# A change to a kernel

A Trainium2 kernel in raw Bass. Each change is traced through the code before it is run; then its result is given, and at the end why.

## The inputs

From the reference program:

~~~python
D_MODEL = 2048
BATCH = 1
SEQ = 512
DEPTH = 2
DEC_BATCH = 8
DEC_SEQ = 4
PAST_LEN = 4096
PAGE_SIZE = 128
N_MIXERS = 2
N_RWKV = (DEPTH + 1) // 2
N_HGRN = DEPTH // 2
RWKV_HEAD = 64
RWKV_HEADS = D_MODEL // RWKV_HEAD
RWKV_DECAY_LORA = max(32, int(round(1.8 * D_MODEL ** 0.5 / 32)) * 32)
RWKV_AAA_LORA = max(32, int(round(1.8 * D_MODEL ** 0.5 / 32)) * 32)
RWKV_MV_LORA = max(32, int(round(1.3 * D_MODEL ** 0.5 / 32)) * 32)
RWKV_GN_EPS = 1e-5 * RWKV_HEAD
N_SHIFT_MIX = 6
HGRN_EXPAND = 128
HGRN_HEADS = D_MODEL // HGRN_EXPAND
HGRN_DK = HGRN_EXPAND
HGRN_DV = D_MODEL // HGRN_HEADS
HGRN_CHUNK = 64
NORM_EPS = 1e-6
GATE_FLOOR = 1e-30
kernel_name = 'hybrid_rwkv7_hgrn2_decode_step'
_drawn_inputs = setup_inputs
def setup_inputs(seed: int = 0) -> dict:
    key = jax.random.key(seed)
    ks = jax.random.split(key, 32)
    f32 = jnp.float32
    D = D_MODEL
    nrm = lambda kk, shape, s: s * jax.random.normal(kk, shape, f32)
    return {
        'x_prompt': nrm(ks[0], (BATCH, SEQ, D), 1.0),
        'x_sample': nrm(ks[1], (DEC_BATCH, DEC_SEQ, D), 1.0),
        'state_rwkv_shift': nrm(ks[2], (N_RWKV, DEC_BATCH, D), 1.0),
        'state_rwkv_wkv': nrm(ks[3], (N_RWKV, DEC_BATCH, RWKV_HEADS, RWKV_HEAD, RWKV_HEAD), 0.5),
        'state_hgrn': nrm(ks[4], (N_HGRN, DEC_BATCH, HGRN_HEADS, HGRN_DK, HGRN_DV), 0.5),
        'norm_pre': 1.0 + nrm(ks[5], (DEPTH, D), 0.02),
        'norm_post': 1.0 + nrm(ks[6], (DEPTH, D), 0.02),
        'rwkv_mu': jax.random.uniform(ks[7], (N_RWKV, N_SHIFT_MIX, D), f32),
        'rwkv_w_in': nrm(ks[8], (N_RWKV, 4, D, D), D ** -0.5),
        'rwkv_w0': jax.random.uniform(ks[9], (N_RWKV, D), f32, -4.0, 1.0),
        'rwkv_w1': nrm(ks[10], (N_RWKV, D, RWKV_DECAY_LORA), D ** -0.5),
        'rwkv_w2': nrm(ks[11], (N_RWKV, RWKV_DECAY_LORA, D), 0.1 * RWKV_DECAY_LORA ** -0.5),
        'rwkv_a0': nrm(ks[12], (N_RWKV, D), 0.1),
        'rwkv_a1': nrm(ks[13], (N_RWKV, D, RWKV_AAA_LORA), D ** -0.5),
        'rwkv_a2': nrm(ks[14], (N_RWKV, RWKV_AAA_LORA, D), RWKV_AAA_LORA ** -0.5),
        'rwkv_v0': nrm(ks[15], (N_RWKV - 1, D), 0.1),
        'rwkv_v1': nrm(ks[16], (N_RWKV - 1, D, RWKV_MV_LORA), D ** -0.5),
        'rwkv_v2': nrm(ks[17], (N_RWKV - 1, RWKV_MV_LORA, D), RWKV_MV_LORA ** -0.5),
        'rwkv_k_k': 0.85 + nrm(ks[18], (N_RWKV, D), 0.05),
        'rwkv_k_a': 1.0 + nrm(ks[19], (N_RWKV, D), 0.05),
        'rwkv_r_k': nrm(ks[20], (N_RWKV, RWKV_HEADS, RWKV_HEAD), 0.1),
        'rwkv_ln_w': 1.0 + nrm(ks[21], (N_RWKV, D), 0.02),
        'rwkv_ln_b': nrm(ks[22], (N_RWKV, D), 0.01),
        'rwkv_w_o': nrm(ks[23], (N_RWKV, D, D), D ** -0.5),
        'hgrn_w_in': nrm(ks[24], (N_HGRN, D, 4 * D), D ** -0.5),
        'hgrn_lb_logits': nrm(ks[25], (N_HGRN, HGRN_HEADS * HGRN_DK), 0.5),
        'hgrn_norm_w': 1.0 + nrm(ks[26], (N_HGRN, HGRN_DV), 0.02),
        'hgrn_w_o': nrm(ks[27], (N_HGRN, D, D), D ** -0.5),
    }
def setup_inputs(seed=0):
    import zlib
    import numpy as np
    out = dict(_drawn_inputs(seed))
    spreads = {}
    factors = {'norm_post': 2.768,
     'rwkv_w1': 7.069,
     'rwkv_w2': 7.203,
     'rwkv_ln_w': 3.422,
     'rwkv_ln_b': 6.774,
     'hgrn_norm_w': 5.279}
    for name, (base, spread) in spreads.items():
        noise = np.random.default_rng([zlib.crc32(name.encode()), seed]).standard_normal(out[name].shape)
        drawn = base * np.exp(spread * noise) if base else spread * noise
        out[name] = __import__('jax').numpy.asarray(drawn.astype(out[name].dtype))
    for name, factor in factors.items():
        out[name] = (out[name] * factor).astype(out[name].dtype)
    return out
~~~

## The kernel

This version passes the check below. Parts that the changes do not touch are left out, as marked.

~~~python
from collections import namedtuple
from contextlib import ExitStack
import numpy as np
import concourse.bass as bass
from concourse import mybir
ALU = mybir.AluOpType
ACT = mybir.ActivationFunctionType
F32 = mybir.dt.float32
F32R = mybir.dt.float32r
P = 128
D = 2048
KT = D // P
# ... lines 13 to 15 left out
T = SEQ + SMP
# ... lines 17 to 83 left out
def rwkv(nc, keep, d):
    with ExitStack() as ctx:
        R = Region(nc, ctx, "w")
        params, eps = keep.params, keep.eps
        HP = 1 + SEQ + NB * (DS + 1)
        lora, raw, w_hi, w_lo, o = keep.lora, keep.raw, keep.w_hi, keep.w_lo, keep.o
# ... lines 90 to 100 left out
        hn, nxt = area.sb("h", [P, KT, HP]), area.sb("nxt", [P, KT, T])
        x = nxt
        over = Area(nc, "e", area.at)
        mix = [rstd, area.sb("mix1", [P, T])]
# ... lines 105 to 126 left out
        MT, Mak, Mrb, TiT, Ti, X = (early.sb(n, [P, SEQ]) for n in ("MT", "Mak", "Mrb", "TiT", "Ti", "X"))
        Btok, Ktok, Atok, Vtok = (early.sb(n, [P, SEQ]) for n in ("Btok", "Ktok", "Atok", "Vtok"))
        at_b = early.sb("at_b", [P, NB * (C + DS)])
        bds, kds = early.sb("bds", [P, C]), early.sb("kds", [P, C])
        Ms, toks = early.sb("Ms", [P, 4 * C]), early.sb("toks", [P, 3 * C])
        assert early.at <= nc.sbuf_usable_end
        zs = later.sb("zt", [P, T])
        ybuf, yc, ysq, rs = (later.sb(n, [P, T]) for n in ("ybuf", "yc", "ysq", "rs"))
        Mrk, R0, U0, TA, G, S, rhoE = (later.sb(n, [P, SEQ]) for n in ("Mrk", "R0", "U0", "TA", "G", "S", "rhoE"))
        Rs = later.sb("Rs", [P, HD])
        Us = [later.sb(f"Us{b}", [P, HD]) for b in range(2)]
        Um, Vm, Sd = (later.sb(n, [P, NB, HD]) for n in ("Um", "Vm", "Sd"))
        assert later.at <= early_at
        pair = [R.ps(f"pair{b}", [P, 2, 512]) for b in range(4)]
# ... lines 141 to 147 stand in the diff
                   "raw_in0 raw_in1 raw_hi raw_lo tile_ready evac stored0 stored1")
        s = R.sems("const_in r_in k_in0 k_in1 v_in z_in w2w_in w2a_in S0_in zeroed "
                   "ss_mm ksq ssm lnk rn lora_w lora_a sgw sga scan csx Wi We Wp W kf k2 rk bonus_mm bv kkn bb rho "
                   "at bt kt at_b bds kds "
                   "r0ta_mm r0 ta u0_mm u0 g_mm g wh_mm rhoe_mm rhoe chain_mm state y_mm y_ev eyed "
                   "strict_mm MT tit0 ti x_mm X yt_mm tit mak "
                   "incl_mm mrb mrk bk_mm btok ktok av_mm atok vtok "
                   "sm_mm sMs stoks sR_mm sR sMU_mm sU sy_mm sy Vm Um Sd sd_mm snew "
                   "mean_mm ysq yc var_mm lnv rs yn yb yz "
                   "wp_out ws_out o_in o_hi o_lo", "c")
        k_in = [s.k_in0, s.k_in1]
        X_AT = (0, 4, 8, 12, 14, 16)
        x_in = {X_AT[m]: sem for m, sem in enumerate((p.x_in0, p.x_in1, p.x_in2, p.x_in3, p.x_in4))}
        LAG = 6
        raw_in, stored, w1_in = [p.raw_in0, p.raw_in1], [p.stored0, p.stored1], [p.w1_in0, p.w1_in1]
        NPRJ = 4
        NT = NPRJ * KT
        NLORA = 2 * KT
        LORA_AT = {slot: range(4 * (slot - 2), 4 * slot - 4) for slot in range(2, 10)}
# ... lines 167 to 173 left out
        def groups(t, kt=None):
# ... lines 175 to 179 left out
        def rows(hh):
            return slice(HD * hh, HD * hh + HD)
        def q32(g):
            return slice(HC * g, HC * g + HC)
        def cut(t, c):
            return t[:, c * C:(c + 1) * C]
        def by_chunk(t, c0=0):
            return t[:, c0 * C:SEQ].rearrange("p (c t) -> p c t", t=C)
        def each(mask, c0=0):
            return mask[:, :].unsqueeze(1).broadcast_to([P, NCH - c0, C])
        @block.sync
        def _(sp):
            sp.dma_start(ones[:, :], keep.const("ones")).then_inc(p.ones_in, 16)
            for k0, k1 in zip(X_AT, X_AT[1:]):
# ... lines 194 to 202 stand in the diff
                sp.dma_start(rt[:, :], d.rkvz[0][j]).then_inc(s.r_in, 16)
            def load_v(j):
                sp.dma_start(vt[:, :], d.rkvz[2][j]).then_inc(s.v_in, 16)
            def load_w2w(j):
                sp.dma_start(w2[:, 0, :], d.w2[0][j]).then_inc(s.w2w_in, 16)
            def load_w2a(j):
                sp.dma_start(w2[:, 1, :], d.w2[1][j]).then_inc(s.w2a_in, 16)
            def load_state(j):
                sp.dma_start(S0[:, :, :], d.wkv[j]).then_inc(s.S0_in, 16)
            def first_pair(n):
                if n == 51:
                    sp.wait_ge(p.last_ready, 2)
                    sp.dma_start(d.last, last[:, :, :]).then_inc(p.last_out, 16)
                    sp.wait_ge(p.x_hi_ready, NT)
                    sp.wait_ge(p.x_lo_ready, NT)
# ... lines 218 to 227 left out
                elif n == 56:
                    sp.wait_ge(s.lora_w, 1)
                    load_w2w(1)
                elif n == 57:
                    sp.wait_ge(s.lora_a, 1)
                    load_w2a(1)
                elif n == 58:
# ... lines 235 to 238 left out
                elif n == 59:
# ... lines 240 to 242 left out
                elif n == 62:
                    sp.wait_ge(s.lora_w, 2)
                    load_w2w(2)
            for n in range(2, NT):
# ... lines 247 to 250 left out
                sp.dma_start(raw[n % 2][:, :], d.w_in[n]).then_inc(raw_in[n % 2], 16)
                first_pair(n)
                for i in LORA_AT.get(n - 3, ()):
# ... lines 254 to 261 left out
            sp.wait_ge(p.tile_ready, NT)
            for i in range(KT):
# ... lines 264 to 266 left out
                if i == KT - 3:
                    sp.wait_ge(p.raw_hi, NT)
                    sp.wait_ge(p.raw_lo, NT)
                    for b in range(2):
                        sp.dma_start(raw[b][:, :], d.rwkv_wo[b]).then_inc(s.o_in, 16)
# ... lines 272 to 294 left out
                    sp.wait_ge(s.bv, j + 1)
                    sp.wait_ge(s.av_mm, j + 1)
                    sp.wait_ge(s.sm_mm, j + 1)
                    load_v(h)
                if h + 1 < KT:
                    sp.wait_ge(s.lora_w, h + 1)
                    load_w2w(h + 1)
                if i >= 0:
                    sp.wait_ge(s.state, NCH * (i + 1))
                    sp.dma_start(d.wkv_p[i], cut(S, NCH - 1)).then_inc(s.wp_out, 16)
            for sem in (s.wp_out, s.ws_out):
                sp.wait_ge(sem, 16 * KT)
        def level_ps(j):
            return l_ps if j else c1_ps
# ... lines 309 to 319 stand in the diff
                pe.wait_ge(p.lora_mix, 2 * i + 2)
                pe.wait_ge(w1_in[i % 2], 16 * (i // 2 + 1))
                if i == 0:
                    pe.wait_ge(p.rstd_ready, 1)
                for a in range(2):
                    mm = pe.matmul(pair[2 + n][0:LORA, a, 0:TH], w1[i % 2][:, :],
                                   mix[i % 2][:, a * TH:(a + 1) * TH], start=(kt == 0), stop=(kt == KT - 1))
                mm.then_inc(p.lora_used, 1)
            def over_halves(lhsT, rhs):
                for a in range(2):
                    mm = pe.matmul(q[:, a, 0:TH], lhsT, rhs[:, a * TH:(a + 1) * TH], start=True, stop=True)
                return mm
            def quarter(out, o_half, lhsT, rhs, i_half, start=True, stop=True):
                return pe.matmul(out[rows(o_half)], lhsT[rows(i_half)], rhs[rows(i_half)], start=start, stop=stop,
# ... lines 334 to 359 left out
            def rank_a(j):
                pe.wait_ge(s.w2a_in, 16 * (j + 1))
                pe.wait_ge(s.sgw, j + 1)
                over_halves(w2[:, 1, :], lora[1]).then_inc(s.lora_a, 1)
# ... lines 364 to 493 left out
                over_halves(k.center[:, :], ybuf).then_inc(s.mean_mm, 1)
            def variance(i):
                pe.wait_ge(s.ysq, i + 1)
                pe.wait_ge(s.yc, i + 1)
                over_halves(k.bones[:, :], ysq).then_inc(s.var_mm, 1)
            def first_pair(n, kt):
                if (n, kt) == (51, 2):
                    pe.wait_ge(s.const_in, 16)
                    pe.wait_ge(p.lora_out, 2)
                    square_sum(0)
                elif (n, kt) == (51, 9):
                    rank_w(0)
                elif (n, kt) == (52, 8):
# ... lines 507 to 517 stand in the diff
                elif (n, kt) == (56, 6):
                    square_sum(1)
                elif (n, kt) == (56, 13):
                    rank_w(1)
                elif 57 <= n < 57 + NL and kt == 3:
                    level_x(0, n - 56)
                elif 57 <= n < 57 + NL and kt == 9:
                    level_yt(0, n - 56)
                elif (n, kt) == (63, 4):
                    pe.wait_ge(p.evac, 63)
# ... lines 528 to 533 stand in the diff
                    pe.wait_ge(p.raw_lo, n + 1)
                    if n == 2:
                        pe.wait_ge(p.rstd_ready, 1)
                pe.wait_ge(p.x_hi_ready, kt + 1)
                pe.wait_ge(p.x_lo_ready, kt + 1)
                mm = dense_kt(pe, pair[(0, 1, 3)[n]], w_hi[n], w_lo[n], x_hi, x_lo, kt)
                if kt == KT - 1:
                    mm.then_inc(p.tile_ready, 1)
            for kt in range(3):
                first_three(0, kt)
            for kt in range(3):
                first_three(1, kt)
            for kt in range(3, KT):
                first_three(0, kt)
# ... lines 548 to 552 left out
            for n in range(3, NT):
# ... lines 554 to 557 left out
                steps = dict(zip((7, 10, 13, 15), LORA_AT.get(n - 1, ())))
                for kt in range(KT):
                    if n % KT == 0:
                        pe.wait_ge(p.x_hi_ready, n + kt + 1)
                        pe.wait_ge(p.x_lo_ready, n + kt + 1)
                    mm = dense_kt(pe, pair[b], w_hi[b], w_lo[b], x_hi, x_lo, kt)
                    if kt == KT - 1:
                        mm.then_inc(p.tile_ready, 1)
                    elif n % KT == KT - 1 and n != NT - 1:
                        mm.then_inc(p.kt_used, 1)
                    if kt in steps:
                        lora_step(steps[kt])
                    first_pair(n, kt)
            pe.wait_ge(p.evac, NT)
# ... lines 572 to 578 stand in the diff
                    first_right(i)
                    sample_step(i, 1)
                    sample_step(i, 2)
                    g_and_value_y(i)
                    u_and_value_state(i)
                if front:
                    bonus(j)
                if back:
                    rho_rest(i)
                    u_state(i)
                    sample_states(i)
                    chain(i, 1)
                if front:
                    strict(j)
                if back:
                    chain(i, 2)
                if ahead:
# ... lines 596 to 599 left out
                if front:
# ... lines 601 to 607 left out
                if front:
# ... lines 609 to 612 left out
                if front:
# ... lines 614 to 619 left out
                if front:
# ... lines 621 to 624 left out
                if front:
# ... lines 626 to 629 left out
                if front:
# ... lines 631 to 634 left out
                if front:
                    level_x(j, 4)
                    inclusive(j)
                    level_yt(j, 4)
                if ahead:
                    rank_w(h)
                if back:
                    chain(i, 7)
                if front:
                    level_x(j, 5)
                    sample_right(j)
                    level_yt(j, 5)
        @block.scalar
        def _(act):
            for kt in range(0, KT, 2):
# ... lines 650 to 657 stand in the diff
                act.wait_ge(raw_in[n % 2], 16 * (n // 2 + 1))
                if n >= 3:
                    act.wait_ge(p.tile_ready, n - 1)
                act.copy(w_hi[2 if n == 2 else n % 2][:, :], raw[n % 2][:, :]).then_inc(p.raw_hi, 1)
            def own_sequence(dst, kt, n, sem):
                act.activation(dst[:, 0:SEQ], now(hn, kt), ACT.Copy, scale=omu[:, kt, n:n + 1]).then_inc(sem, 1)
            def own_part(dst, kt, n, sem):
                own_sequence(dst, kt, n, sem)
                act.activation(fours(dst[:, SEQ:T]), groups(hn, kt)[:, :, 1:], ACT.Copy, scale=omu[:, kt, n:n + 1]
                               ).then_inc(sem, 1)
            def evacuate(n):
                func = ACT.Silu if n // KT == NPRJ - 1 else ACT.Copy
                act.wait_ge(p.tile_ready, n + 1)
                act.wait_ge(stored[n % 2], 16 * (n // 2))
                act.activation(halves(stage[n % 2][:, :]), pair[3 if n == 2 else n % 2][:, :, 0:TH], func).then_inc(p.evac, 1)
                act.wait_ge(p.evac, n + 1)
                act.dma_start(d.rkvz[n // KT][n % KT], stage[n % 2][:, :]).then_inc(stored[n % 2], 16)
            def gate_w(j):
                act.wait_ge(s.lora_w, j + 1)
                if j:
                    act.wait_ge(s.at, j)
                act.activation(halves(csx[:, :]), q[:, :, 0:TH], ACT.Sigmoid, bias=par(params, "w0", j)).then_inc(s.sgw, 1)
# ... lines 680 to 686 left out
            def key_square(h):
                act.wait_ge(k_in[h % 2], 16 * (h // 2 + 1))
                act.activation(ksq[:, :], kt_[h % 2][:, :], ACT.Square, scale=par(params, "k_k", h)).then_inc(s.ksq, 1)
# ... lines 690 to 715 left out
            def first_pair(n):
                if n == 50:
                    act.wait_ge(p.x_lo_ready, NT)
                    key_square(0)
                elif n == 51:
                    key_root(0)
                elif n == 52:
                    gate_w(0)
                elif n == 53:
                    gate_a(0)
                    decay_before(0)
                elif n == 54:
                    key_square(1)
                    act.wait_ge(s.const_in, 16)
                    decay_after(0)
                elif n == 55:
                    b_and_k_tokens(0)
                    a_and_v_tokens(0)
# ... lines 734 to 762 stand in the diff
                        act.activation(halves(lora[m][:, :]), pair[2 + m][0:LORA, :, 0:TH], func).then_inc(p.lora_out, 1)
                first_pair(n + 1)
                nx = n // KT + 1
                for kt in NEXT_AT.get(n, ()):
                    act.wait_ge(p.x_lo_ready, KT * (nx - 1) + kt + 1)
                    act.wait_ge(p.x_hi_ready, KT * (nx - 1) + kt + 1)
                    own_part(nxt[:, kt, :], kt, nx, p.nxt_u)
                if n % KT == KT - 2 and n != NT - 2:
                    for kt in range(KT):
                        act.wait_ge(p.nxt_ready, 2 * (KT * (nx - 1) + kt + 1))
                        if kt < KT - 1:
                            act.wait_ge(p.kt_used, (KT - 1) * (nx - 1) + kt + 1)
                        else:
                            act.wait_ge(p.tile_ready, n + 2)
                        act.copy(x_hi[:, kt, :], nxt[:, kt, :]).then_inc(p.x_hi_ready, 1)
            act.wait_ge(p.tile_ready, NT)
# ... lines 779 to 785 stand in the diff
                    for b in range(2):
                        act.copy(w_hi[b][:, :], raw[b][:, :]).then_inc(s.o_hi, 1)
                if back:
                    act.wait_ge(s.sR_mm, i + 1)
                    act.copy(Rs[:, :], cut(m_ps, 0)).then_inc(s.sR, 1)
                if front:
                    gate_a(j)
                if back:
                    act.wait_ge(s.r0ta_mm, i + 1)
                    act.copy(TA[:, C:], c1_ps[:, C:]).then_inc(s.ta, 1)
                    act.copy(R0[:, :], c0_ps[:, :]).then_inc(s.r0, 1)
                if front:
                    decay_before(j)
                if back:
                    act.wait_ge(s.u0_mm, i + 1)
                    act.copy(U0[:, :], c0_ps[:, :]).then_inc(s.u0, 1)
                if ahead:
                    key_square(h)
                if front:
# ... lines 805 to 808 left out
                if ahead:
                    key_root(h)
                if front:
# ... lines 812 to 815 left out
                if front:
                    a_and_v_tokens(j)
                if back:
                    act.wait_ge(s.mean_mm, i + 1)
                    act.activation(halves(ysq[:, :]), q[:, :, 0:TH], ACT.Square).then_inc(s.ysq, 1)
                    if i:
                        act.wait_ge(s.yz, i)
                    act.copy(halves(yc[:, :]), q[:, :, 0:TH]).then_inc(s.yc, 1)
                    act.wait_ge(s.var_mm, i + 1)
                    act.activation(halves(rs[:, :]), q[:, :, 0:TH], ACT.Ln, scale=1.0 / HD, bias=eps[:, 1:2]
                                   ).then_inc(s.lnv, 1)
                if front:
                    sample_tokens(j)
                if back:
                    act.wait_ge(s.lnv, i + 1)
                    act.activation(rs[:, :], rs[:, :], ACT.Exp, scale=-0.5).then_inc(s.rs, 1)
        @block.gpsimd
# ... lines 833 to 839 stand in the diff
            for t in (at_b, bds, kds):
                pool.memset(t[:, :], 0.0).then_inc(s.zeroed, 1)
            pool.wait_ge(s.const_in, 16)
            pool.wait_ge(p.tile_ready, NT)
            seq = k.seq[:, :].unsqueeze(2).broadcast_to([P, NB, HD])
            for i in range(-1, KT):
                j = i + 1
                if i >= 0:
                    pool.wait_ge(s.We, 2 * i + 2)
                    pool.wait_ge(s.S0_in, 16 * (i + 1))
                    if i:
                        pool.wait_ge(s.ws_out, 16 * i)
                    pool.tensor_tensor(Sd[:, :, :], S0[:, :, :],
                                       We[i % 2][:, NCH:].unsqueeze(2).broadcast_to([P, NB, HD]), ALU.mult
                                       ).then_inc(s.Sd, 1)
                    pool.wait_ge(s.stoks, i + 1)
                    pool.tensor_tensor(Vm[:, :, :], cut(toks, 2).unsqueeze(1).broadcast_to([P, NB, HD]), seq, ALU.mult
                                       ).then_inc(s.Vm, 1)
                    pool.wait_ge(s.sU, 3 * i + 3)
                    pool.tensor_tensor(Um[:, :, :], Us[0][:, :].unsqueeze(1).broadcast_to([P, NB, HD]), seq, ALU.mult
                                       ).then_inc(s.Um, 1)
# ... lines 861 to 870 stand in the diff
                dve.wait_ge(p.raw_hi, n + 1)
                if n >= 3:
                    dve.wait_ge(p.tile_ready, n - 1)
                b = 2 if n == 2 else n % 2
                dve.tensor_tensor(w_lo[b][:, :], raw[n % 2][:, :], w_hi[b][:, :].bitcast(F32),
                                  ALU.subtract).then_inc(p.raw_lo, 1)
            def ago_sequence(dst, kt, n, sem):
                dve.scalar_tensor_tensor(dst[:, 0:SEQ], ago(hn, kt), par(params, f"mu{n}", kt), dst[:, 0:SEQ],
                                         ALU.mult, ALU.add).then_inc(sem, 1)
            def add_ago(dst, kt, n, sem):
                mu = par(params, f"mu{n}", kt)
                ago_sequence(dst, kt, n, sem)
                dve.scalar_tensor_tensor(fours(dst[:, SEQ:T]), groups(hn, kt)[:, :, 0:DS], mu, fours(dst[:, SEQ:T]),
                                         ALU.mult, ALU.add).then_inc(sem, 1)
            def low_part(kt):
                dve.tensor_tensor(x_lo[:, kt, :], nxt[:, kt, :], x_hi[:, kt, :].bitcast(F32), ALU.subtract
                                  ).then_inc(p.x_lo_ready, 1)
            def link(i, c):
                dve.wait_ge(s.chain_mm, (NCH - 1) * i + c)
                dve.scalar_tensor_tensor(cut(S, c), cut(c0_ps, c), We[i % 2][:, c:c + 1], cut(S, c), ALU.mult, ALU.add
# ... lines 891 to 894 left out
            def add_tit(j, l):
                dve.wait_ge(s.yt_mm, NL * j + l)
                dve.tensor_tensor(TiT[:, :], level_ps(j)[:, :], TiT[:, :], ALU.add).then_inc(s.tit, 1)
# ... lines 898 to 903 left out
            def sample_u(i, n):
                dve.wait_ge(s.sMU_mm, 3 * i + n + 1)
                dve.tensor_tensor(Us[n % 2][:, :], cut(m_ps, 0), Rs[:, :], ALU.add).then_inc(s.sU, 1)
# ... lines 907 to 914 left out
            def decay_sum(j):
                dve.wait_ge(s.sgw, j + 1)
                dve.tensor_tensor_scan(cs[:, :], k.reset[:, :], csx[:, :], 0.0, ALU.mult, ALU.add).then_inc(s.scan, 1)
# ... lines 918 to 923 left out
            def new_key(j):
                dve.wait_ge(k_in[j % 2], 16 * (j // 2 + 1))
                dve.wait_ge(s.kf, j + 1)
                dve.scalar_tensor_tensor(k2[:, :], k2[:, :], 1.0, kt_[j % 2][:, :], ALU.add, ALU.mult).then_inc(s.k2, 1)
# ... lines 928 to 978 left out
            def first_pair(n):
                if n == 51:
                    dve.wait_ge(p.x_hi_ready, NT)
                    key_floor(0)
                elif n == 52:
# ... lines 984 to 986 left out
                elif n == 53:
# ... lines 988 to 992 left out
                elif n == 54:
                    removal(0)
                    bonus_out(0)
                    dve.wait_ge(s.zeroed, 3)
                    sample_inputs(0)
                    decayed_r(0)
                elif n == 55:
                    first_inverse(0)
                    key_matrix(0)
                elif n == 56:
                    removal_matrix(0)
                    key_floor(1)
                elif 57 <= n < 57 + NL:
                    if n == 57:
                        key_unit(1)
                    mask_x(0, n - 56)
                    if n - 56 < NL:
                        add_tit(0, n - 56)
                        turn_ti(0, n - 56)
                elif n == NT - 1:
                    sample_masks(0)
            dve.wait_ge(p.rstd_ready, 1)
            smp = x[:, :, SEQ:T]
            by_seq = smp.rearrange("p k (b j) -> p k b j", j=DS)
            tmp = stage[0][:, 0:KT * SMP].rearrange("p (k b j) -> p k b j", b=NB, j=DS)
            def every(t, n):
                return t[:, :, n:n + 1].unsqueeze(3).broadcast_to([P, KT, NB, DS])
# ... lines 1020 to 1028 stand in the diff
            own_rows(1)
            dve.wait_ge(p.shifted, 1)
            dve.wait_ge(p.h_smp, 1)
# ... lines 1032 to 1041 stand in the diff
            split_lo(0)
            for kt in range(1, KT + 1):
                if kt < KT:
                    dve.wait_ge(p.h_ready, kt + 1)
                    dve.wait_ge(p.u_ready, kt + 1)
                    ago_sequence(nxt[:, kt, :], kt, 0, p.mix_ready)
                if kt + 1 < KT:
                    own_rows(kt + 1)
                dve.wait_ge(p.x_hi_ready, kt)
                dve.wait_ge(p.mix_ready, kt)
                dve.wait_ge(p.s_mix, 1)
                low_part(kt - 1)
                if kt == 2:
                    split_lo(1)
                elif kt == 6:
# ... lines 1057 to 1068 stand in the diff
                    dve.wait_ge(p.nxt_u, 2 * (KT * (nx - 1) + kt + 1))
                    add_ago(nxt[:, kt, :], kt, nx, p.nxt_ready)
                if n % KT == KT - 2 and n != NT - 2:
                    for kt in range(KT):
                        dve.wait_ge(p.x_hi_ready, KT * nx + kt + 1)
                        dve.wait_ge(p.nxt_ready, 2 * (KT * (nx - 1) + kt + 1))
                        low_part(kt)
            dve.wait_ge(p.tile_ready, NT)
            for i in range(KT):
                j, h = i + 1, i + 2
                back, front, ahead = i >= 0, 0 <= j < KT, h < KT
                if front:
                    decay_sum(j)
                if back:
# ... lines 1083 to 1087 left out
                if front:
# ... lines 1089 to 1091 left out
                if front:
# ... lines 1093 to 1096 left out
                if front:
                    bonus_rows(j)
                if back:
                    dve.wait_ge(s.g_mm, i + 1)
                    dve.tensor_tensor(by_chunk(G, 1), by_chunk(c1_ps, 1), each(k.eye, 1), ALU.add).then_inc(s.g, 1)
                if front:
                    inputs_by_decay(j)
                if back:
                    dve.wait_ge(s.rhoe_mm, i + 1)
                    dve.tensor_tensor(rhoE[:, C:], c1_ps[:, C:], rho[:, C:SEQ], ALU.add).then_inc(s.rhoe, 1)
                if front:
# ... lines 1108 to 1115 left out
                if front:
                    bonus_out(j)
                if back:
                    dve.wait_ge(s.sd_mm, i + 1)
                    dve.wait_ge(s.Sd, i + 1)
                    dve.tensor_tensor(Sd[:, :, :].rearrange("p b v -> p (b v)"), m_ps[:, :],
                                      Sd[:, :, :].rearrange("p b v -> p (b v)"), ALU.add).then_inc(s.snew, 1)
                    link(i, 2)
                if front:
# ... lines 1125 to 1127 left out
                if ahead:
                    key_floor(h)
                if front:
# ... lines 1131 to 1134 left out
                if front:
# ... lines 1136 to 1139 left out
                if front:
# ... lines 1141 to 1143 left out
                if front:
                    add_tit(j, 2)
                    turn_ti(j, 2)
                if ahead:
                    key_unit(h)
                if front:
# ... lines 1150 to 1159 left out
                if i == KT - 1:
                    for b in range(2):
                        dve.wait_ge(s.o_hi, b + 1)
                        dve.tensor_tensor(w_lo[b][:, :], raw[b][:, :], w_hi[b][:, :].bitcast(F32), ALU.subtract
                                          ).then_inc(s.o_lo, 1)
                if back:
# ... lines 1166 to 1171 left out
                    dve.scalar_tensor_tensor(yc[:, :], yc[:, :], par(params, "ln_b", i), bv[i % 2][:, :], ALU.add, ALU.add
                                             ).then_inc(s.yb, 1)
                if front:
                    mask_x(j, 5)
                if back:
                    dve.wait_ge(s.yb, i + 1)
                    dve.wait_ge(s.z_in, 16 * (i + 1))
                    if i == 0:
                        dve.wait_ge(p.last_out, 16)
                        for b in range(2):
                            dve.wait_ge(stored[b], 16 * (NT // 2))
                    dve.tensor_tensor(o[:, i, :], yc[:, :], zs[:, :], ALU.mult).then_inc(s.yz, 1)
def trunk(nc, keep, d):
    with ExitStack() as ctx:
# ... lines 1186 to 1192 left out
        raw, w_hi, w_lo, o = keep.raw, keep.w_hi, keep.w_lo, keep.o
# ... lines 1194 to 1207 left out
        x1_row = rows + [raw[b][:, T * i:T * i + T] for b in range(2) for i in range(3)]
# ... lines 1209 to 1214 left out
        s = R.sems("const_in " + " ".join(f"x_in{n}" for n in range(KT)) + " "
                   "raw_in0 raw_in1 raw_hi raw_lo tile_ready evac hi lo "
                   "sq_ready sq_used acc ss_mm ln rstd scaled t x1 x1_out y y_out "
                   "zeroed lb_a lb_b states_in s_out sn_out "
                   "sig f1 f2 kg qr q1 zs kx qx ex lev_mm lev_ev s_ev a_ev "
                   "vt_mm vtok kt_mm ktok kv_mm S o_mm so_mm o_ev osq os_mm oln ors sd vm sn_mm sn on yz")
        x_in = list(s[1:1 + KT])
        raw_in = [s.raw_in0, s.raw_in1]
        H0, H1 = KT, 5 * KT
        NT = 6 * KT
# ... lines 1225 to 1239 left out
        def _(sp):
            def weights(g):
# ... lines 1242 to 1244 left out
                sp.dma_start(raw[g % 2][:, :], weight_tile(g)).then_inc(raw_in[g % 2], 16)
# ... lines 1246 to 1254 left out
            for kt in range(NR):
                sp.dma_start(x_row[kt], d.xT[kt]).then_inc(x_in[kt], 16)
            for g in range(4, H0 + 3):
                weights(g)
            for kt in range(NR, KT):
                sp.wait_ge(s.x1, kt - NR + 1)
                sp.dma_start(x_row[kt], d.xT[kt]).then_inc(x_in[kt], 16)
# ... lines 1262 to 1285 left out
            for kt in range(NR):
                sp.dma_start(x1_row[kt], d.x1[kt]).then_inc(x_in[kt], 16)
            for g in range(H1 + 4, NT):
                weights(g)
            sp.wait_ge(s.raw_hi, NT - 2)
            sp.wait_ge(s.raw_lo, NT - 2)
            for kt in range(NR, KT):
                sp.dma_start(x1_row[kt], d.x1[kt]).then_inc(x_in[kt], 16)
# ... lines 1294 to 1299 left out
        def _(pe):
            def begin(g):
# ... lines 1302 to 1307 left out
                elif g >= H1 + 2:
# ... lines 1309 to 1314 left out
            def dense(g, steps):
                begin(g)
                for kt in range(KT):
                    part(g, kt)
                    if kt in steps:
                        steps[kt]()
            def two_dense(g, first_x, steps):
                for n in range(KT + LAG):
# ... lines 1323 to 1331 left out
                    if n in steps:
                        steps[n]()
# ... lines 1334 to 1345 left out
            def next_sums(n):
# ... lines 1347 to 1350 left out
                mm.then_inc(s.ss_mm if n == KT - 1 else s.sq_used, 1)
            def level(e, n):
# ... lines 1353 to 1356 left out
                elif n == 1:
# ... lines 1358 to 1365 left out
                elif e:
# ... lines 1367 to 1379 left out
                elif n == 6:
# ... lines 1381 to 1478 left out
            for g in range(H1 + 2, NT - 1):
                dense(g, {})
            dense(NT - 1, {8: lambda: out_sums(2, 2 * KT - 4)})
            out_last(2, KT - 1).then_inc(s.ss_mm, 1)
        @block.scalar
        def _(act):
            def split_hi(g):
                act.wait_ge(raw_in[g % 2], 16 * (g // 2))
                act.wait_ge(s.tile_ready, g - 1)
                act.copy(w_hi[g % 2][:, :], raw[g % 2][:, :]).then_inc(s.raw_hi, 1)
            def square(q, n, src):
                if q == 1:
                    if n >= 2:
                        act.wait_ge(s.sq_used, n - 1)
                elif n >= 3:
# ... lines 1494 to 1497 left out
                act.activation(src if src is dst else (halves(dst[:, :]) if src.shape[1] == 2 else dst[:, :]), src, ACT.Square
# ... lines 1499 to 1524 left out
            for g in range(H0):
# ... lines 1526 to 1528 left out
                split_hi(g + 2)
# ... lines 1530 to 1572 left out
            def out_copy(e):
# ... lines 1574 to 1580 left out
                act.activation(sq[:, :], o[:, e, :], ACT.Square).then_inc(s.osq, 1)
# ... lines 1582 to 1590 left out
            for e in range(KT):
                n = H0 + 4 * e
                if e:
# ... lines 1594 to 1596 left out
                    split_hi(n + 2)
                    act.wait_ge(s.evac, n + 2)
                    silu(qr, s.qr)
                    split_hi(n + 3)
                else:
                    act.wait_ge(s.tile_ready, n + 1)
                    act.copy(halves(F[:, :]), pair[n % 2][:, :, 0:TH]).then_inc(s.evac, 1)
                    split_hi(n + 2)
# ... lines 1605 to 1610 left out
                    split_hi(n + 3)
                split_hi(n + 4)
# ... lines 1613 to 1617 left out
                if e < KT - 1:
                    act.wait_ge(s.evac, n + 4)
                    silu(zs, s.zs)
                    split_hi(n + 5)
# ... lines 1622 to 1624 left out
            split_hi(H1 + 1)
# ... lines 1626 to 1636 left out
            for g in range(H1, NT):
                if g == NT - 1:
                    act.activation(warm[:, :], eps[:, 0:1], ACT.Ln)
                out_tile(2, g, "post1")
                if g + 2 < NT:
                    split_hi(g + 2)
            root(2, rstd)
        @block.gpsimd
        def _(pool):
            for t in (A, Dg, As):
                pool.memset(t[:, :], 0.0).then_inc(s.zeroed, 1)
# ... lines 1648 to 1662 left out
        def _(dve):
            def split_lo(g):
                dve.wait_ge(s.raw_hi, g - 1)
                dve.wait_ge(s.tile_ready, g - 1)
                dve.tensor_tensor(w_lo[g % 2][:, :], raw[g % 2][:, :], w_hi[g % 2][:, :].bitcast(F32),
                                  ALU.subtract).then_inc(s.raw_lo, 1)
            def add_square(q, n):
# ... lines 1670 to 1672 left out
                dve.tensor_tensor(acc[:, :], acc[:, :], squares[n % 2][:, :], ALU.add).then_inc(s.acc, 1)
# ... lines 1674 to 1702 left out
            dve.tensor_scalar(oml[:, :], lb[:, :], -1.0, 1.0, ALU.mult, ALU.add).then_inc(s.lb_a, 1)
            dve.wait_ge(s.lb_a, 5)
            for g in range(H0 - 1):
                if g:
                    add_square(0, g)
                split_lo(g + 2)
            last_tile(0, H0 - 1, "post0")
            split_lo(H0 + 1)
            for kt in range(KT + 1):
# ... lines 1712 to 1715 left out
                if kt < KT:
                    dve.wait_ge(x_in[kt], 16)
                    dve.wait_ge(s.t, kt + 1)
                    dve.tensor_tensor(o[:, kt, :], o[:, kt, :], x_row[kt], ALU.add).then_inc(s.x1, 1)
            dve.wait_ge(s.const_in, 16 * len(names))
            dve.wait_ge(s.zeroed, 3)
            split_lo(H0 + 2)
# ... lines 1723 to 1728 left out
            def gate(e):
                lb_e, oml_e = (t[:, e:e + 1] for t in (lb, oml))
                dve.wait_ge(s.sig, 2 * e + 2)
                dve.tensor_scalar(F[:, :], F[:, :], oml_e, lb_e, ALU.mult, ALU.add).then_inc(s.f1, 1)
# ... lines 1733 to 1742 left out
            def widen(e, l):
# ... lines 1744 to 1756 left out
                elif l == 2:
# ... lines 1758 to 1780 left out
            def chain(e):
# ... lines 1782 to 1787 left out
                for c in range(1, 4):
                    dve.wait_ge(s.S, 4 * e + c)
                    dve.scalar_tensor_tensor(S[c][:, :], S[c - 1][:, :], E[7][:, c:c + 1], blk(tok_ps, c),
                                             ALU.mult, ALU.add).then_inc(s.S, 1)
            def sample_states(e):
                for hb, src in enumerate((lev_ps[1], tok_ps)):
# ... lines 1794 to 1796 left out
                    dve.tensor_tensor(half_s, src[:, :], half_s, ALU.add).then_inc(s.sn, 1)
# ... lines 1798 to 1805 left out
            for e in range(KT):
                n = H0 + 4 * e
                if e:
# ... lines 1809 to 1811 left out
                    split_lo(n + 2)
# ... lines 1813 to 1823 left out
                split_lo(n + 3)
# ... lines 1825 to 1833 left out
                split_lo(n + 4)
# ... lines 1835 to 1838 left out
                if e < KT - 1:
                    chain(e)
                    scaled_out(n + 3, zs)
                    split_lo(n + 5)
# ... lines 1843 to 1846 left out
            split_lo(H1 + 1)
# ... lines 1848 to 1854 left out
            for g in range(H1, NT - 1):
                if g > H1:
                    add_square(2, g - H1)
                if g + 2 < NT:
                    split_lo(g + 2)
            last_tile(2, NT - 1, "post1")
            for kt in range(KT):
                normed(1, kt, H1)
                dve.wait_ge(x_in[kt], 32)
                dve.wait_ge(s.t, KT + kt + 1)
                dve.tensor_tensor(o[:, kt, :], o[:, kt, :], x1_row[kt], ALU.add).then_inc(s.y, 1)
# ... lines 1866 to 1913 left out
def program(nc, d, col):
    with ExitStack() as ctx:
        R = Region(nc, ctx, "keep")
        keep = named(
            params=R.sb("params", [P, KT, NPAR]), eps=R.sb("eps", [P, 4]),
            lora=[R.sb(f"lora{n}", [LORA, T]) for n in range(2)],
            raw_at=nc.sbuf_base, raw=[R.sb(f"raw{b}", [P, D]) for b in range(2)],
# ... lines 1921 to 1926 left out
def kernel(**inputs):
# ... lines 1928 to 1955 left out
    d = named(
# ... lines 1957 to 1964 left out
        w_in=give("w_in", np.concatenate([weight_tiles(g["rwkv_w_in"][0, n]) for n in range(4)])),
# ... lines 1966 to 1987 left out
~~~

## The check

Each version is built for the chip and then run in the instruction-level simulator with its race detector on. The run must end, and the outputs must be finite and agree with the reference within bounds. A version can fail by a data race, a semaphore race, a deadlock, NaN or inf, wrong values, a read of memory that it has not written, or a refusal by the build. The simulator fills memory that was never written with NaN and refuses most reads of bytes that still belong to an earlier tile. The race detector takes semaphore waits and drains, with what follows from them, as order. Queue order serves between TensorE's matmuls and transposes, except in the row-tile case below; on another engine it does not order a compute instruction's write after an earlier compute instruction's read, whatever the distance. It also counts as data races, when nothing orders them, two engines on one PSUM bank and 32-partition quadrant, reads included; two matmuls from different row tiles of one tiling mode into one bank and quadrant; and two Pool instructions in which different Q7 cores both read or both write the same 16 partitions, the cores being counted from each operand's start partition. A wait on an engine's compute instruction covers its earlier compute instructions. Most reads of SBUF or PSUM bytes last written under another tensor's name are refused, padding included.

## Change 1, to the kernel above

~~~diff
--- before.py
+++ after.py
@@ -141,7 +141,7 @@
         q = pair[2]
         l_ps, m_ps, c0_ps, y_ps, c1_ps, f_ps = (pair[b][:, n, :] for b, n in ((0, 0), (0, 1), (1, 0), (1, 1), (3, 0), (3, 1)))
         p = R.sems("ones_in x_in0 x_in1 x_in2 x_in3 x_in4 par_in shift_in omu zeroed w1_in0 w1_in1 "
-                   "sq_even sq_odd sq_used ln_ready rstd_ready hs_scaled h_smp s_own s_ago s_mix "
+                   "sq_even sq_odd sq_here sq_pair sq_used ln_ready rstd_ready hs_scaled h_smp s_own s_ago s_mix "
                    "h_ready shifted last_ready last_out "
                    "u_ready mix_ready x_hi_ready x_lo_ready kt_used nxt_u nxt_ready "
                    "lora_u lora_mix lora_used lora_out "
@@ -194,9 +194,9 @@
                 sp.dma_start(x[:, k0:k1, :], d.xT[k0:k1].rearrange("k p c -> p k c")).then_inc(x_in[k0], 16)
             sp.dma_start(eps[:, :], keep.const("eps")).then_inc(p.par_in, 16)
             sp.dma_start(params[:, :, :], d.params).then_inc(p.par_in, 16)
+            sp.dma_start(raw[0][:, :], d.w_in[0]).then_inc(raw_in[0], 16)
             sp.dma_start(shift[:, :, :], d.shiftT).then_inc(p.shift_in, 16)
-            for n in range(2):
-                sp.dma_start(raw[n][:, :], d.w_in[n]).then_inc(raw_in[n], 16)
+            sp.dma_start(raw[1][:, :], d.w_in[1]).then_inc(raw_in[1], 16)
             def load_k(j):
                 sp.dma_start(kt_[j % 2][:, :], d.rkvz[1][j]).then_inc(k_in[j % 2], 16)
             def load_r(j):
@@ -309,11 +309,11 @@
         @block.tensor
         def _(pe):
             pe.wait_ge(p.ones_in, 16)
-            for kt in range(KT):
-                pe.wait_ge((p.sq_even, p.sq_odd)[kt % 2], kt // 2 + 1)
+            for kt in range(0, KT, 2):
+                pe.wait_ge(p.sq_pair, kt // 2 + 1)
                 for a in range(2):
                     mm = pe.matmul(pair[2][:, a, 0:TH], ones[:, :], hn[:, kt, 1 + a * TH:1 + (a + 1) * TH],
-                                   start=(kt == 0), stop=(kt == KT - 1))
+                                   start=(kt == 0), stop=(kt == KT - 2))
                 mm.then_inc(p.sq_used, 1)
             def lora_step(i):
                 n, kt = i // KT, i % KT
@@ -507,11 +507,11 @@
                     rank_a(0)
                 elif (n, kt) == (53, 12):
                     bonus(0)
-                elif (n, kt) == (54, 12):
+                elif (n, kt) == (55, 1):
                     strict(0)
-                elif (n, kt) == (55, 5):
+                elif (n, kt) == (55, 8):
                     b_and_k_by_token(0)
-                elif (n, kt) == (55, 11):
+                elif (n, kt) == (55, 13):
                     a_and_v_by_token(0)
                 elif (n, kt) == (56, 3):
                     inclusive(0)
@@ -528,6 +528,8 @@
                     samples(0)
                 elif (n, kt) == (63, 11):
                     sample_right(0)
+                elif (n, kt) == (63, 14):
+                    rank_a(1)
             def first_three(n, kt):
                 if kt == 0:
                     pe.wait_ge(p.raw_hi, n + 1)
@@ -572,7 +574,7 @@
             for i in range(KT):
                 j, h = i + 1, i + 2
                 back, front, ahead = i >= 0, 0 <= j < KT, h < KT
-                if front:
+                if front and i:
                     rank_a(j)
                 if back:
                     sample_step(i, 0)
@@ -650,8 +652,10 @@
                 if kt in x_in:
                     act.wait_ge(x_in[kt], 16)
                 act.activation(hn[:, kt, 1:1 + T], x[:, kt, :], ACT.Square).then_inc(p.sq_even, 1)
+                if kt % 4 == 0:
+                    act.activation(hn[:, kt + 1, 1:1 + T], x[:, kt + 1, :], ACT.Square).then_inc(p.sq_odd, 1)
             act.wait_ge(p.par_in, 32)
-            act.wait_ge(p.sq_used, KT)
+            act.wait_ge(p.sq_used, KT // 2)
             recip_root(act, halves(rstd[:, :]), pair[2][:, :, 0:TH], 1.0 / D, eps[:, 0:1],
                        p.ln_ready, p.rstd_ready, 1)
             def split_hi(n):
@@ -734,29 +738,36 @@
                 elif n == 56:
                     key_root(1)
                 elif n == NT - 1:
+                    gate_w(1)
                     sample_tokens(0)
-            split_hi(0)
             act.wait_ge(p.omu, 1)
             for kt in range(KT + 1):
                 if kt < KT:
                     act.wait_ge(p.h_ready, kt + 1)
                     own_sequence(nxt[:, kt, :], kt, 0, p.u_ready)
                 if kt == 0:
+                    split_hi(0)
+                elif kt == 1:
                     split_hi(1)
                     act.wait_ge(p.s_mix, 1)
-                else:
+                if kt:
                     act.wait_ge(p.mix_ready, kt)
                     act.copy(x_hi[:, kt - 1, :], nxt[:, kt - 1, :]).then_inc(p.x_hi_ready, 1)
                 if kt == 5:
                     split_hi(2)
-            for n in range(NT):
-                evacuate(n)
-                if 1 <= n < NT - 2:
-                    split_hi(n + 2)
-                for i in LORA_AT.get(n, ()):
+            def lora_own(steps):
+                for i in steps:
                     if i >= 2:
                         act.wait_ge(p.lora_used, i - 1)
                     own_part(mix[i % 2], i % KT, 4 + i // KT, p.lora_u)
+            for n in range(NT):
+                evacuate(n)
+                steps = LORA_AT.get(n, ())
+                ahead = 2 if n == 2 else 0
+                lora_own(steps[:ahead])
+                if 1 <= n < NT - 2:
+                    split_hi(n + 2)
+                lora_own(steps[ahead:])
                 for m, func in ((0, ACT.Tanh), (1, ACT.Copy)):
                     if n == 6 + 4 * m:
                         act.wait_ge(p.lora_used, (m + 1) * KT)
@@ -779,7 +790,7 @@
             for i in range(KT):
                 j, h = i + 1, i + 2
                 back, front, ahead = i >= 0, 0 <= j < KT, h < KT
-                if front:
+                if front and i:
                     gate_w(j)
                 if i == KT - 1:
                     act.wait_ge(s.o_in, 32)
@@ -833,7 +844,7 @@
         def _(pool):
             pool.memset(hn[:, :, 0:1], 0.0).then_inc(p.zeroed, 1)
             pool.wait_ge(p.shift_in, 16)
-            pool.wait_ge(p.sq_used, KT)
+            pool.wait_ge(p.sq_used, KT // 2)
             pool.tensor_copy(groups(hn)[:, :, :, 0], shift[:, :, :]).then_inc(p.shifted, 1)
             pool.wait_ge(p.x_hi_ready, NT)
             pool.wait_ge(p.x_lo_ready, NT)
@@ -861,10 +872,16 @@
         @block.vector
         def _(dve):
             mu0 = PAR.index("mu0")
-            for kt in range(1, KT, 2):
-                if kt - 1 in x_in:
-                    dve.wait_ge(x_in[kt - 1], 16)
-                dve.tensor_tensor(hn[:, kt, 1:1 + T], x[:, kt, :], x[:, kt, :], ALU.mult).then_inc(p.sq_odd, 1)
+            for kt in range(0, KT, 2):
+                if kt in x_in:
+                    dve.wait_ge(x_in[kt], 16)
+                if kt % 4:
+                    dve.tensor_tensor(hn[:, kt + 1, 1:1 + T], x[:, kt + 1, :], x[:, kt + 1, :], ALU.mult
+                                      ).then_inc(p.sq_here, 1)
+                dve.wait_ge(p.sq_even, kt // 2 + 1)
+                dve.wait_ge(p.sq_here if kt % 4 else p.sq_odd, kt // 4 + 1)
+                dve.tensor_tensor(hn[:, kt, 1:1 + T], hn[:, kt, 1:1 + T], hn[:, kt + 1, 1:1 + T], ALU.add
+                                  ).then_inc(p.sq_pair, 1)
             dve.wait_ge(p.par_in, 32)
             dve.tensor_scalar(omu[:, :, :], params[:, :, mu0:mu0 + 6], -1.0, 1.0, ALU.mult, ALU.add).then_inc(p.omu, 1)
             def split_lo(n):
@@ -1020,9 +1037,13 @@
             def own_rows(kt):
                 dve.scalar_tensor_tensor(now(hn, kt), x[:, kt, 0:SEQ], par(params, "pre0", kt), rstd[:, 0:SEQ],
                                          ALU.mult, ALU.mult).then_inc(p.h_ready, 1)
+            own_rows(0)
             dve.tensor_tensor(smp, smp, rstd[:, SEQ:T].unsqueeze(1).broadcast_to([P, KT, SMP]), ALU.mult
                               ).then_inc(p.hs_scaled, 1)
-            own_rows(0)
+            dve.wait_ge(p.zeroed, 1)
+            dve.wait_ge(p.h_ready, 1)
+            dve.wait_ge(p.u_ready, 1)
+            ago_sequence(nxt[:, 0, :], 0, 0, p.mix_ready)
             dve.wait_ge(p.hs_scaled, 1)
             dve.tensor_tensor(groups(hn)[:, :, :, 1:], by_seq, every(params, PAR.index("pre0")), ALU.mult
                               ).then_inc(p.h_smp, 1)
@@ -1032,10 +1053,6 @@
             dve.tensor_tensor(tmp, groups(hn)[:, :, :, 0:DS], every(params, mu0), ALU.mult).then_inc(p.s_ago, 1)
             dve.wait_ge(p.omu, 1)
             dve.tensor_tensor(by_seq, groups(hn)[:, :, :, 1:], every(omu, 0), ALU.mult).then_inc(p.s_own, 1)
-            dve.wait_ge(p.zeroed, 1)
-            dve.wait_ge(p.h_ready, 1)
-            dve.wait_ge(p.u_ready, 1)
-            ago_sequence(nxt[:, 0, :], 0, 0, p.mix_ready)
             dve.wait_ge(p.s_own, 1)
             dve.wait_ge(p.s_ago, 1)
             dve.tensor_tensor(by_seq, by_seq, tmp, ALU.add).then_inc(p.s_mix, 1)
@@ -1057,12 +1074,17 @@
                     split_lo(2)
             dve.tensor_copy(last[:, :, 0:1], hn[:, :, SEQ:SEQ + 1]).then_inc(p.last_ready, 1)
             dve.tensor_copy(last[:, :, 1:], groups(hn)[:, :, :, DS]).then_inc(p.last_ready, 1)
+            def lora_ago(steps):
+                for i in steps:
+                    dve.wait_ge(p.lora_u, 2 * i + 2)
+                    add_ago(mix[i % 2], i % KT, 4 + i // KT, p.lora_mix)
             for n in range(NT):
+                steps = LORA_AT.get(n, ())
+                ahead = 2 if n == 2 else 0
+                lora_ago(steps[:ahead])
                 if 1 <= n < NT - 2:
                     split_lo(n + 2)
-                for i in LORA_AT.get(n, ()):
-                    dve.wait_ge(p.lora_u, 2 * i + 2)
-                    add_ago(mix[i % 2], i % KT, 4 + i // KT, p.lora_mix)
+                lora_ago(steps[ahead:])
                 first_pair(n + 1)
                 nx = n // KT + 1
                 for kt in NEXT_AT.get(n, ()):
~~~

### Trace

1. Hunks in order.
 - Semaphores: `sq_here` and `sq_pair` are added.
 - SP: `raw[0]` is loaded before `shift`, `raw[1]` after.
 - PE: the square sum takes 8 even `kt`, waits on `sq_pair`, stops at `KT - 2`.
 - PE `first_pair`: `strict(0)`, `b_and_k_by_token(0)` and `a_and_v_by_token(0)` move later; `rank_a(1)` moves to (63, 14) and is skipped at `i == 0`.
 - ACT: it squares odd rows 1, 5, 9, 13; waits `sq_used` 8; `gate_w(1)` moves to `first_pair(63)`; `split_hi(0)`, `split_hi(1)` and the `s_mix` wait move; two LoRA rows go ahead of `split_hi(4)`.
 - Pool: its `sq_used` wait becomes 8.
 - DVE: it squares rows 3, 7, 11, 15, adds pairs in place in `hn`, issues `own_rows(0)` and `ago_sequence(0)` earlier, and runs two LoRA rows ahead of `split_lo(4)`.

2. Semaphores. The `p` list becomes 47 names and `s` has 100; trunk has 76. Held all together that would be 223, but `rwkv` and `trunk` each open their own `ExitStack`, so at most 147 are held at once, of the 256 on the core, of which some are reserved. No printed name collides.

3. Square sums: is every row written before it is added? At kt=0, ACT writes `hn` rows 0 (`sq_even` 1) and 1 (`sq_odd` 1); DVE waits for both and adds into row 0. At kt=2, DVE squares row 3 (`sq_here` 1), waits `sq_even` 2 and `sq_here` 2//4+1 = 1. At kt=4: `sq_even` 3, `sq_odd` 2. At kt=14: ACT row 14 gives `sq_even` 8; DVE row 15 gives `sq_here` 4, and 14//4+1 = 4. ACT's odd rows total 4, and kt=12 asks `sq_odd` 4. Counts meet exactly, each semaphore from one engine.

4. Inputs of those squares. `x_in` has keys 0, 4, 8, 12, 14. ACT's row kt+1 for kt=0, 4, 8, 12 lies in the chunk just awaited (12 covers 12 and 13). DVE now waits on all five keys itself; row 15 falls under key 14. The same-engine read of row 3 follows a wait on `sq_here`, which the skill's VectorE page requires, since its drain does not make a read after write safe.

5. PE side. It waits `sq_pair` 1..8, starts at kt=0, stops at 14, and increments `sq_used` 8 times. ACT and Pool both wait for `KT // 2` = 8. The sum of 16 squares is complete in eight pair rows, so rstd is unchanged up to rounding.

6. Reuse of `hn` odd rows: PE no longer reads row 1, so does anything order DVE's read of it before the Pool and `own_rows` writes? The add that reads row 1 increments `sq_pair`; PE waits for it, then `sq_used`; Pool waits `sq_used` directly, DVE waits `rstd_ready`, which ACT gives after `sq_used`. The read is ordered before both.

7. Reuse of `x` (which is `nxt`). DVE's in-place scaling writes `x[:, :, SEQ:T]`. ACT's reads ended by `sq_even` 8 and `sq_odd` 4, both awaited by DVE; DVE's own square reads ended by `sq_here` 4, also awaited. That holds.

8. Earlier `own_rows(0)` and `ago_sequence(0)`. `own_rows(0)` reads columns 0:512 of `x` and raises `h_ready` to 1. ACT's `own_sequence` then writes `nxt[:, 0, 0:SEQ]` while DVE may be scaling columns 512:544; the bytes are disjoint. `ago_sequence` waits `zeroed`, `h_ready` 1 and `u_ready` 1, all moved with it, so its column 0 and destination are ready. ACT reaches `u_ready` 1 after `omu` and `h_ready` 1 only, so this DVE wait cannot hang.

9. Start-up cycle? ACT kt=0: `own_sequence(0)`, `split_hi(0)`. DVE then does `ago`, the sample work, `own_rows(1)` (`h_ready` 2), `s_mix`, and `split_lo(0)` needing `raw_hi` 1, already issued. ACT kt=1: `own_sequence(1)`, `split_hi(1)`, then `s_mix`, then `if kt:` copies x_hi row 0. `nxt[:, 0, :]` includes sample columns, and `s_mix` precedes the copy. DVE kt=1 needs `u_ready` 2 and `x_hi_ready` 1. Each is produced without anything later from DVE. `own_sequence(1)` before `s_mix` writes only columns 0:512 of row 1, whose read ended with `h_ready` 2.

10. SP order: `raw[0]` then `shift`, with no waits between. Pool's `shift_in` wait still ends. The targets and semaphores of the transfers are unchanged.

11. LoRA ahead. Slot 2 gives rows 0..3; `ahead` is 2. ACT: evacuate(2), own rows 0 and 1 (no `lora_used` wait), `split_hi(4)`, rows 2 and 3. `mix[0]` is rstd: are its DVE readers done? evacuate(2) waits `tile_ready` 3, which needs PE's `x_lo_ready` 16, after all `own_rows`. DVE: ago rows 0, 1 need `lora_u` 2 and 4, then `split_lo(4)` needs `raw_hi` 5, which ACT issues without awaiting DVE's rows 2 or 3. Tile 2 needs `raw_lo` 3 and tile 3 needs 4, both issued earlier. ACT row 2 waits `lora_used` 1, from PE step 0 in tile 3, which needs `lora_mix` 2 from DVE's early pair. No cycle. Other slots take `steps[0:]`; `()` slices cleanly.

12. Later `strict`, b/k, a/v. Their PE order stays bonus, strict, b/k, a/v, inclusive. DVE reaches `first_inverse(0)` in n=54 after `split_lo(56)`, and ACT its tokens after `split_hi(56)`; so tile 56's `raw_lo` and `raw_hi` do not stand behind them. Their bodies are left out; the relative order of calls, and the dense banks pair[0]/pair[1], do not change.

13. `gate_w(1)` and `rank_a(1)`. ACT at n=62: evacuate(62) waits `tile_ready` 63, then `gate_w(1)` waits `lora_w` 2 (from (56, 13)) and `at` 1 (item 0). It precedes `sample_tokens(0)`, so PE at (63, 14) gets `sgw` 2. Is q overwritten between? Earlier q had to survive to the loop's `gate_w(1)` after all of these steps, so no later printed step wrote it; `level_ps(0)` is `c1_ps`, in pair[3]. `rank_a(1)` writes q only after `sgw` 2, so ACT's read is over.

14. `csx` rewritten early: could an item-0 reader still run? Its body lines are partly left out, but ACT's `split_hi(61)` needs a raw load behind the emptying of tile 59, far past DVE's n=53 work; with `at` 1 this orders the item-0 decay reads. `w2[:, 1, :]` for item 1 comes from SP n=57 and `rank_a` waits 32. In the loop `if front and i` drops both calls exactly once, so `sgw` and `lora_a` totals stay 16.

15. Weighing: no fault was followed to a failure. The riskiest new access is the early `csx` write with q read beside PE's tile 63, closed by `act.wait_ge(s.at, j)` and `pe.wait_ge(s.sgw, j + 1)`. Residual doubt rests on omitted bodies. The forecast is a pass.

Verdict before the run: it passes the check (chance of passing: 85 in 100).

### Result

The version passed the check. It also gave the right result on a Trainium2 chip.

## Why change 1 passed

A near version failed with a semaphore race:

~~~text
SemaphoreRace: Activation (I-17278) increments semaphore 113:w_sq_odd from 2 to 3 and is not ordered after DVE (I-19223)'s wait for it >= 2, which can be met by DVE (I-19220) (incremented it to 2) and also by this update: on hardware the wait may pass after either.
~~~

From that version to this one (the hunks that bear on the fault; 8 others are left out):

~~~diff
--- before.py
+++ after.py
@@ -142,5 +142,5 @@
         l_ps, m_ps, c0_ps, y_ps, c1_ps, f_ps = (pair[b][:, n, :] for b, n in ((0, 0), (0, 1), (1, 0), (1, 1), (3, 0), (3, 1)))
         p = R.sems("ones_in x_in0 x_in1 x_in2 x_in3 x_in4 par_in shift_in omu zeroed w1_in0 w1_in1 "
-                   "sq_even sq_odd sq_pair sq_used ln_ready rstd_ready hs_scaled h_smp s_own s_ago s_mix "
+                   "sq_even sq_odd sq_here sq_pair sq_used ln_ready rstd_ready hs_scaled h_smp s_own s_ago s_mix "
                    "h_ready shifted last_ready last_out "
                    "u_ready mix_ready x_hi_ready x_lo_ready kt_used nxt_u nxt_ready "
@@ -875,7 +878,7 @@
                 if kt % 4:
                     dve.tensor_tensor(hn[:, kt + 1, 1:1 + T], x[:, kt + 1, :], x[:, kt + 1, :], ALU.mult
-                                      ).then_inc(p.sq_odd, 1)
+                                      ).then_inc(p.sq_here, 1)
                 dve.wait_ge(p.sq_even, kt // 2 + 1)
-                dve.wait_ge(p.sq_odd, kt // 2 + 1)
+                dve.wait_ge(p.sq_here if kt % 4 else p.sq_odd, kt // 4 + 1)
                 dve.tensor_tensor(hn[:, kt, 1:1 + T], hn[:, kt, 1:1 + T], hn[:, kt + 1, 1:1 + T], ALU.add
                                   ).then_inc(p.sq_pair, 1)
~~~

The likeliest place to break was the new split of odd squares: ACT takes rows 1, 5, 9, 13 and DVE takes 3, 7, 11, 15. DVE must know that the row it adds is finished.

The passing version gives each engine its own count: ACT raises `p.sq_odd`, DVE raises `p.sq_here`, and the wait is `dve.wait_ge(p.sq_here if kt % 4 else p.sq_odd, kt // 4 + 1)`. At kt=2 that is `sq_here` 1, which only row 3 can give.

The near version put both engines on `sq_odd` and waited for `kt // 2 + 1`. At kt=2 the wait for 2 was meant for ACT's row 1 plus DVE's row 3. ACT's next odd square, likely row 5, depends on nothing from DVE, so ACT rows 1 and 5 alone could reach 2. The message says this: I-17278 raises `w_sq_odd` from 2 to 3, unordered after I-19223's wait for 2, met by I-19220 or by that update. DVE could then add row 3 before its square had landed; the VectorE page says same-engine program order does not make that read safe. That stale read on a chip is not run. The deciding rule comes from the message: a wait must not be satisfiable by different unordered increments.

The trace in hindsight. Step 3 decided it: "Counts meet exactly, each semaphore from one engine" is the property that the near version lacked, and its recount holds, with four increments each on `sq_odd` and `sq_here`. Step 4 adds the needed wait before row 3 is read. Step 15 ranked the early `csx` write as riskiest, while the near version failed in the squares. Steps 12 to 14 rest partly on left-out bodies: the order after `strict`, the survival of q, and the raw load said to follow "the emptying of tile 59". Tile 3's `raw_lo` wait in step 11 is also unprinted. The pass settles these doubts for the checker, and the chip run gave the right result.

To carry over. When work counted by one semaphore is split between two engines that do not wait for each other, check for every wait whether a different mix of increments can reach its value; one count per engine, with its own threshold, closes it.
